# A change to a kernel

A Trainium2 kernel in raw Bass. Each change is traced through the code before it is run; then its result is given, and at the end why.

## The inputs

From the reference program:

~~~python
D_MODEL = 1024
BATCH = 1
SEQ = 512
DEPTH = 1
N_META = 16
EPS = 1e-6
DA_HEADS = 4
DA_HEAD_DIM = 64
DA_V_DIM = 2 * DA_HEAD_DIM
DA_WIDTH = DA_HEADS * DA_V_DIM
ROPE_THETA = 500000.0
ROPE_DIM = DA_HEAD_DIM // 4
Q_BLOCK = 128
GLA_HEADS = 4
GLA_DK = 64
GLA_DV = 128
GLA_WIDTH = GLA_HEADS * GLA_DV
GLA_GATE_RANK = 16
GLA_TAU = 16.0
GLA_CHUNK = 64
MIX_WIDTH = DA_WIDTH + GLA_WIDTH
IN_SIZES = (DA_HEADS * 2 * DA_HEAD_DIM, DA_HEADS * 2 * DA_HEAD_DIM, DA_WIDTH, GLA_HEADS * GLA_DK, GLA_HEADS * GLA_DK, GLA_WIDTH, GLA_WIDTH, GLA_GATE_RANK, GLA_GATE_RANK)
IN_WIDTH = sum(IN_SIZES)
PEER_HEADS = 8
PEER_NKEYS = 128
PEER_EXPERTS = PEER_NKEYS * PEER_NKEYS
PEER_KEY_DIM = 128
PEER_TOPK = 16
PEER_BLOCK = 256
POOL_WINDOWS = (2, 4, 8, 16)
N_POOL_GROUPS = 4
D_POOL = D_MODEL // 2
POOL_GROUP = D_POOL // N_POOL_GROUPS
N_HEADS = 8
D_LAT = D_MODEL // 8
N_IDX_HEADS = 8
D_IDX = 32
INDEX_SCALE = (N_IDX_HEADS ** -0.5) * (D_IDX ** -0.5)
ATTN_SCALE = D_LAT ** -0.5
def setup_inputs(seed=0):
    out = dict(first_inputs(seed))
    for name, value in second_inputs(seed + 1).items():
        if name != "x":
            out[name + "_2"] = value
    return out
def setup_inputs(seed=0):
    import zlib
    import numpy as np
    out = dict(_drawn_inputs(seed))
    spreads = {}
    factors = {'gla_norm_w': 2.697, 'b_gate_2': 8.0, 'kv_norm_g_2': 3.579}
    for name, (base, spread) in spreads.items():
        noise = np.random.default_rng([zlib.crc32(name.encode()), seed]).standard_normal(out[name].shape)
        drawn = base * np.exp(spread * noise) if base else spread * noise
        out[name] = jnp.asarray(drawn.astype(out[name].dtype))
    for name, factor in factors.items():
        out[name] = (out[name] * factor).astype(out[name].dtype)
    return out
~~~

## The kernel

This version passes the check below. Parts that the changes do not touch are left out, as marked.

~~~python
import collections
import itertools
import math
from contextlib import ExitStack
import numpy as np
import concourse.bass as bass
from concourse import mybir
F32 = mybir.dt.float32
F32R = mybir.dt.float32r
BF16 = mybir.dt.bfloat16
U32 = mybir.dt.uint32
ALU = mybir.AluOpType
ACT = mybir.ActivationFunctionType
AX = mybir.AxisListType
P = 128
D = 1024
KD = D // P
T = 512
NT = T // P
META = 16
TM = META + T
HM = TM // 2
BANK = 512
NBANK = 8
# ... lines 25 to 34 left out
GLA_HEADS, GLA_DK, GLA_DV, GLA_TAU, CHUNK, RANK = 4, 64, 128, 16.0, 64, 16
NCHUNK = T // CHUNK
CONSTS = {}
def _const_layout():
    at = 0
    for name, width in (("ident", P), ("causal", P), ("causal_fill", P), ("iota", P), ("sum_f", P + 2),
# ... lines 41 to 47 left out
def const_table():
# ... lines 49 to 57 left out
    put("ident", np.eye(P, dtype=np.float32))
# ... lines 59 to 79 left out
class Chain:
    def __init__(self, eng, sem):
        self.eng, self.sem, self.n = eng, sem, 0
        self.turn, self.per_turn = None, 0
    def __call__(self, ins):
        ins.then_inc(self.sem, 1)
        self.n += 1
        now = self.n if self.turn is None else self.n + self.turn * self.per_turn
        self.eng.wait_ge(self.sem, now)
    def loop(self, turn, per_turn):
        self.turn, self.per_turn, self.start = turn, per_turn, self.n
    def end_loop(self, turns):
        assert self.n - self.start == self.per_turn, (self.n - self.start, self.per_turn)
        self.n = self.start + self.per_turn * turns
        self.turn = None
SEMAPHORES = []
class Scope:
    def __init__(self, nc, ctx, name):
        self.nc, self.ctx, self.name = nc, ctx, name
    def sb(self, name, shape, dt=F32, side="left"):
        return self.ctx.enter_context(self.nc.sbuf_tensor(f"{self.name}_{name}", shape, dt, side=side))
    def sem(self, name):
        sem = self.nc.alloc_semaphore(f"{self.name}_{name}")
# ... lines 103 to 106 left out
class WeightRing:
    def __init__(self, s, side="left"):
        self.raw = s.sb("w_raw", [P, SLOTS, SLAB, BANK], side=side)
        self.hi = s.sb("w_hi", [P, SLOTS, SLAB, BANK], F32R, side=side)
        self.lo = s.sb("w_lo", [P, SLOTS, SLAB, BANK], F32R, side=side)
# ... lines 112 to 125 left out
    def round_hi(self, act, n, slot, turn, width=BANK, rows=SLAB):
        act.wait_ge(self.landed[slot], (turn + 1) * 16)
        act.wait_ge(self.slot_free, n + 1)
        act.activation(self.hi[:, slot, :rows, :width], self.raw[:, slot, :rows, :width], ACT.Copy)\
            .then_inc(self.hi_ready, 1)
    def take_lo(self, pool, n, slot, width=BANK, rows=SLAB):
        pool.wait_ge(self.hi_ready, n + 1)
        pool.tensor_tensor(self.lo[:, slot, :rows, :width], self.raw[:, slot, :rows, :width],
                           self.hi[:, slot, :rows, :width].bitcast(F32), ALU.subtract)\
# ... lines 135 to 146 left out
class Gemm:
    def __init__(self, s, ring, bank, name="", banks=NBANK):
        self.ring, self.bank, self.banks = ring, bank, banks
# ... lines 150 to 181 left out
    def on_sync(self, sp, b, turn=0, part=slice(None)):
        for i in range(b["slabs"])[part]:
            n = b["slab0"] + i
            self.ring.load(sp, n + turn * b["per"][0], n % SLOTS, b["slab"](i, turn))
    def on_scalar(self, act, b, turn=0, part=slice(None)):
        for i in range(b["slabs"])[part]:
            n = b["slab0"] + i
            self.ring.round_hi(act, n + turn * b["per"][0], n % SLOTS,
                               n // SLOTS + turn * (b["per"][0] // SLOTS), b["width"])
    def on_gpsimd(self, pool, b, turn=0, part=slice(None)):
        for i in range(b["slabs"])[part]:
            n = b["slab0"] + i
            self.ring.take_lo(pool, n + turn * b["per"][0], n % SLOTS, b["width"])
    def on_tensor(self, pe, b, turn=0, between=None):
        ring = self.ring
        for i in range(b["slabs"]):
            n = b["slab0"] + i
            pe.wait_ge(ring.lo_ready, n + 1 + turn * b["per"][0])
            for kk in range(SLAB):
                kt = i * SLAB + kk
                first, final = kt == 0, kt == b["ktiles"] - 1
                for j, m in enumerate(b["ms"]):
                    n_tile = b["tile0"] + j
                    if first:
                        pe.wait_ge(self.bank_free, n_tile + 1 + turn * b["per"][1])
                    frees = ring.slot_free if kk == 0 and j == 0 else None
                    out = self.bank[:, n_tile % self.banks, :]
                    wh, wl = ring.hi[:, n % SLOTS, kk, :], ring.lo[:, n % SLOTS, kk, :]
# ... lines 210 to 219 left out
            if between:
                between(i)
    def take(self, eng, b, use, turn=0):
        for j, m in enumerate(b["ms"]):
            n = b["tile0"] + j
            eng.wait_ge(self.tile_done, n + 1 + turn * b["per"][1])
            use(j, m, self.bank[:, n % self.banks, :]).then_inc(self.bank_free, 1)
class RowStats:
# ... lines 228 to 236 left out
    def on_scalar(self, act, ready):
        for t in range(self.tiles + 1):
            if t < self.tiles:
                ready(act, t)
                if t:
                    act.wait_ge(self.squared, t)
                src, n = self.tile(t)
                act.activation(self.junk[0:n, :], src, ACT.Square, accum_out=self.ss[0:n, t:t + 1])\
                    .then_inc(self.squared, 1)
            if t:
                n = self.tile(t - 1)[1]
                act.wait_ge(self.meaned, t)
                act.activation(self.root[0:n, t - 1:t], self.ss[0:n, t - 1:t], ACT.Sqrt).then_inc(self.rooted, 1)
    def on_vector(self, dve, chain, use):
        for t in range(self.tiles + 1):
            if t < self.tiles:
                n = self.tile(t)[1]
                dve.wait_ge(self.squared, t + 1)
                dve.tensor_scalar(self.ss[0:n, t:t + 1], self.ss[0:n, t:t + 1], 1.0 / self.width, EPS, ALU.mult,
                                  ALU.add).then_inc(self.meaned, 1)
            if t:
                n = self.tile(t - 1)[1]
                dve.wait_ge(self.rooted, t)
                chain(dve.reciprocal(self.rstd[0:n, t - 1:t], self.root[0:n, t - 1:t]))
                use(t - 1)
class NormColumns:
    def __init__(self, s, rows, meta, gain_col, hi, lo, ident, bank, xs=None, junk=None,
                 gain_landed=None):
        self.gain_landed = gain_landed
        self.stats = RowStats(s, rows, meta, junk=junk)
        self.meta, self.gain, self.hi, self.lo, self.ident, self.bank = meta, gain_col, hi, lo, ident, bank
        self.xs = s.sb("n_xs", [P, self.stats.tiles, D]) if xs is None else xs
        self.mtmp = s.sb("n_mtmp", [P, KD, META]) if meta is not None else None
        self.scaled, self.turned = s.sem("n_scaled"), s.sem("n_turned")
# ... lines 271 to 277 stand in the diff
        if self.gain_landed is not None:
            act.wait_ge(self.gain_landed, 16)
        for k in range(KD):
# ... lines 281 to 292 stand in the diff
            dve.wait_ge(self.hi_done, k + 1)
            dve.scalar_tensor_tensor(self.lo[:, k, self.cols], self.bank[:, k, :], self.gain[:, k:k + 1],
                                     self.hi[:, k, self.cols].bitcast(F32), ALU.mult, ALU.subtract)\
                .then_inc(self.done, 1)
        if self.meta is not None:
            dve.wait_ge(self.turned, KD + 1)
            src = self.bank[:, 0, 0:KD * META].rearrange("p (k m) -> p k m", k=KD)
            gain = self.gain[:, :].unsqueeze(2).to_broadcast([P, KD, META])
            chain(dve.tensor_tensor(self.mtmp[:, :, :], src, gain, ALU.mult))
            hi = self.hi[:, :, 0:META]
            chain(dve.tensor_copy(hi, self.mtmp[:, :, :]))
            dve.tensor_tensor(self.lo[:, :, 0:META], self.mtmp[:, :, :], hi.bitcast(F32), ALU.subtract)\
                .then_inc(self.done, 1)
    def total(self):
        return KD + (self.meta is not None)
    def on_tensor(self, pe):
        for t in range(NT):
            pe.wait_ge(self.scaled, t + 1)
            for k in range(KD):
                last = pe.transpose(self.bank[:, k, t * P:(t + 1) * P], self.xs[:, t, k * P:(k + 1) * P],
                                    self.ident)
                if t == NT - 1:
                    last.then_inc(self.turned, 1)
        if self.meta is not None:
            pe.wait_ge(self.scaled, NT + 1)
            pe.wait_ge(self.done, 1)
            for k in range(KD):
                last = pe.transpose(self.bank[:, 0, k * META:(k + 1) * META],
                                    self.xs[0:META, NT, k * P:(k + 1) * P], self.ident[0:META, 0:META])
            last.then_inc(self.turned, 1)
def phase_project_1(nc, bank, const, io, life):
    with ExitStack() as ctx:
# ... lines 325 to 328 left out
        xh, xl = s.sb("xh", [P, KD, TM], F32R), s.sb("xl", [P, KD, TM], F32R)
        gain = s.sb("gain", [P, KD])
# ... lines 331 to 338 left out
        c_landed, g_landed = s.sem("const_landed"), s.sem("gain_landed")
# ... lines 340 to 344 left out
        S = {n: s.sem(n) for n in names}
        ident = const[:, CONSTS["ident"][0]:CONSTS["ident"][1]]
        with ExitStack() as first:
            f = Scope(nc, first, "pn")
            h, junk = f.sb("h", [P, NT + 1, D]), f.sb("junk", [P, D])
            norm = NormColumns(f, h[:, 0:NT, :], h[0:META, NT, :], gain, xh, xl, ident, bank, xs=h, junk=junk,
                               gain_landed=g_landed)
# ... lines 352 to 367 left out
        def rows(kt, m):
            c = slice(META + m * P, META + (m + 1) * P) if m >= 0 else slice(0, P)
            return xh[:, kt, c], xl[:, kt, c]
        def columns(kt, half):
            c = slice(half * HM, (half + 1) * HM)
            return xh[:, kt, c], xl[:, kt, c]
        def part(kind, c0, width, meta, dst, dst_meta, f0=0):
            return dict(kind=kind, slab=lambda i, turn: weight_slab(io["w_in"], i, c0, width), width=width,
# ... lines 376 to 389 left out
        def _(sp):
            sp.dma_start(gain[:, :], io["ln1_w"]).then_inc(g_landed, 16)
# ... lines 392 to 407 left out
        def _(pool):
# ... lines 409 to 412 left out
        def _(act):
            slabs = iter(range(SLOTS - 1, gr_b["slab0"] + gr_b["slabs"]))
            def round_to(slab):
                for n in slabs:
                    b, i = blocks[n * SLAB // KD], n % (KD // SLAB)
                    gemm.on_scalar(act, b, 0, slice(i, i + 1))
                    if n == slab:
                        return
            norm.on_scalar(act, lambda e, t: e.wait_ge(x_landed[t], 16),
                           lambda: gemm.on_scalar(act, blocks[0], 0, AHEAD))
# ... lines 423 to 430 left out
            for g in range(4):
                act.wait_ge(S["b_done"], g + 1)
                at_end = CHUNK - 1 if g < 2 else 0
                act.activation(ends[:, g, :], bank[:, SIDE + 1 + g % 2, :]
                               .rearrange("p (c i) -> p c i", i=CHUNK)[:, :, at_end], ACT.Copy)
# ... lines 436 to 446 left out
            for g in range(4):
                act.wait_ge(S["k_turned"], g + 1)
                act.activation(ksT[:, g, :, :].rearrange("p t c -> p (t c)"), bank[:, SIDE + 1 + g % 2, :], ACT.Copy)\
                    .then_inc(S["k_taken"], 1)
            act.wait_ge(S["k_turned"], 5)
            act.activation(kmT[:, :], bank[0:META, SIDE + 1, 0:GK], ACT.Copy).then_inc(S["k_taken"], 1)
            act.wait_ge(S["decayed"], 1)
            for i in range(4):
                round_to(v_b["slab0"] + i + 2)
                if i == 0:
                    act.wait_ge(S["kv_done"], 1)
                    for m in range(2):
                        last = act.activation(st[:, m, 0, :], bank[:, SIDE, m * GLA_DV:(m + 1) * GLA_DV], ACT.Copy,
                                              scale=decay_m[:, m:m + 1])
                    last.then_inc(S["kv_taken"], 1)
                for n in (2 * i, 2 * i + 1):
                    d, cp, half = chunk_units[n]
                    act.wait_ge(S["kv_done"], n + 2)
                    for j in range(2):
                        for m in range(2):
# ... lines 467 to 470 left out
                            last = act.activation(st[:, g, to, :],
                                                  bank[:, SIDE + (n + 1) % 3, (j * 2 + m) * GLA_DV:(j * 2 + m + 1) * GLA_DV],
                                                  ACT.Copy, scale=decay[:, g, ch:ch + 1])
# ... lines 474 to 476 left out
        def _(pe):
            ring.open_slots(pe)
            pe.wait_ge(c_landed, 16)
            norm.on_tensor(pe)
            pe.wait_ge(norm.done, norm.total())
# ... lines 482 to 485 left out
            for t, n in tiles:
                if t >= 2:
                    pe.wait_ge(S["y_taken"], t - 1)
                cols = slice(META + t * P, META + (t + 1) * P) if t < NT else slice(0, META)
                pe.matmul(bank[0:n, SIDE + 1 + t % 2, :], L["zT"][rows96, 0, cols], w2[rows96, :], start=True, stop=True)\
# ... lines 491 to 515 left out
            for g in range(4):
# ... lines 517 to 519 left out
                for t in range(NT):
                    last = pe.transpose(bank[:, SIDE + 1 + g % 2, t * P:(t + 1) * P], ks[:, g, t * P:(t + 1) * P], ident)
# ... lines 522 to 524 left out
            for m in range(2):
                last = pe.transpose(bank[0:META, SIDE + 1, m * P:(m + 1) * P], km[:, m, :], ident)
            last.then_inc(S["k_turned"], 1)
            def within_chunks(t):
# ... lines 529 to 532 left out
                for d in range(2):
                    for hd in range(GLA_HEADS):
                        g, hp = 2 * d + hd // 2, hd % 2
                        r = slice(hp * GLA_DK, (hp + 1) * GLA_DK)
                        cols = slice((2 * d + hd // 2) * P, (2 * d + hd // 2 + 1) * P)
                        last = pe.matmul(bank[:, SIDE + 1 + hp, cols], ks[r, g, t * P:(t + 1) * P],
                                         qs[r, g, t * P:(t + 1) * P], start=True, stop=True)
                last.then_inc(S["a_done"], 1)
            gemm.on_tensor(pe, k_b, between=within_chunks)
# ... lines 542 to 571 left out
            gemm.on_tensor(pe, v_b, between=states_after)
            def outputs(u):
# ... lines 574 to 580 left out
                for m in range(2):
                    hd = 2 * m + hp
                    r = slice(hp * GLA_DK, (hp + 1) * GLA_DK)
                    cols = slice(m * GLA_DV, (m + 1) * GLA_DV)
                    pe.matmul(bank[:, b, cols], at[:, t, (hp * 2 + m) * P:(hp * 2 + m + 1) * P],
                              L["gv"][:, t, hd * GLA_DV:(hd + 1) * GLA_DV], start=True, stop=False,
                              skip_group_check=True)
                    for cp in range(2):
                        ch = 2 * t + cp
                        out = bank[cp * CHUNK:(cp + 1) * CHUNK, b, cols]
# ... lines 591 to 601 left out
            gemm.on_tensor(pe, gr_b, between=outputs_after)
        @block.vector
        def _(dve):
# ... lines 605 to 609 left out
            norm.on_vector(dve, chain)
# ... lines 611 to 715 left out
def phase_diff_attention(nc, bank, const, io, life):
    with ExitStack() as ctx:
# ... lines 718 to 727 left out
        nmax, total, inv = s.sb("nmax", [P, 4]), s.sb("total", [P, 4]), s.sb("inv", [P, 4])
# ... lines 729 to 739 left out
        ident = const[:, CONSTS["ident"][0]:CONSTS["ident"][1]]
# ... lines 741 to 748 left out
        def _(sp):
# ... lines 750 to 753 left out
        def _(act):
# ... lines 755 to 762 left out
            for r in range(len(turns) + 3):
                if r >= 3:
# ... lines 765 to 768 left out
                    act.activation(aTm[:, e % 2, :], bank[0:META, M_BANK, 0:P], ACT.Copy)
                    act.activation(aT[:, e % 2, :], bank[:, W_BANK + e % 2, :], ACT.Copy).then_inc(aT_ready, 1)
                if r < len(turns):
                    for c in range(2):
# ... lines 773 to 776 left out
                        act.activation(p[:, r % 2, c, :], scores_of(r, c), ACT.Exp,
                                       bias=nmax[:, u % 4:u % 4 + 1], accum_out=total[:, u % 4:u % 4 + 1])\
                            .then_inc(exped, 1)
        @block.tensor
        def _(pe):
            def columns(n, src):
                if n >= 4:
                    pe.wait_ge(cols_ready, n - 3)
                for t in range(NT):
                    last = pe.transpose(bank[:, n % 4, t * P:(t + 1) * P], src(t), ident)
# ... lines 787 to 791 left out
            for hd in range(DA_HEADS):
                last = pe.transpose(bank[:, 4, hd * META:(hd + 1) * META], km[:, hd * P:(hd + 1) * P],
                                    ident[0:META, 0:META])
            last.then_inc(tp, 1)
            pe.wait_ge(cols_ready, 2 * DA_HEADS + 1)
            for r in range(len(turns) + 3):
# ... lines 798 to 809 left out
                if 2 <= r <= len(turns) + 1:
# ... lines 811 to 813 left out
                    pe.transpose(bank[0:META, M_BANK, 0:P], a[:, e % 2, 0:META], ident)
                    for kt in range(NT):
                        last = pe.transpose(bank[:, W_BANK + e % 2, kt * P:(kt + 1) * P],
                                            a[:, e % 2, META + kt * P:META + (kt + 1) * P], ident)
# ... lines 818 to 831 left out
        def _(dve):
# ... lines 833 to 877 left out
            for r in range(len(turns) + 4):
# ... lines 879 to 882 left out
                if 1 <= r <= len(turns):
# ... lines 884 to 888 left out
                    chain(dve.reciprocal(inv[:, o:o + 2], total[:, o:o + 2]))
# ... lines 890 to 896 left out
class TurnColumns:
    def __init__(self, s, source, hi, lo, ident, bank, name="t_"):
        self.source, self.hi, self.lo, self.ident, self.bank = source, hi, lo, ident, bank
        self.turned, self.hi_done, self.done = s.sem(name + "turned"), s.sem(name + "hi"), s.sem(name + "done")
    def on_tensor(self, pe, ks):
        for k in ks:
            for t in range(NT):
                last = pe.transpose(self.bank[:, k, t * P:(t + 1) * P], self.source(k, t), self.ident)
            last.then_inc(self.turned, 1)
    def on_scalar(self, act, ks):
        for k in ks:
            act.wait_ge(self.turned, k + 1)
            act.activation(self.hi[:, k, :], self.bank[:, k, :], ACT.Copy).then_inc(self.hi_done, 1)
    def on_vector(self, dve, ks):
        for k in ks:
            dve.wait_ge(self.hi_done, k + 1)
            dve.tensor_tensor(self.lo[:, k, :], self.bank[:, k, :], self.hi[:, k, :].bitcast(F32), ALU.subtract)\
                .then_inc(self.done, 1)
PEER_H, PEER_KEYS, PEER_K = 8, 128, 16
HP = 2 * PEER_H
def phase_mix_out(nc, bank, const, io, life):
    dead = list(SEMAPHORES)
    SEMAPHORES.clear()
    with ExitStack() as ctx:
        s = Scope(nc, ctx, "mo")
        mix, mix_g, h = life["mix"], life["mix_g"], life["h"]
        xh, xl = s.sb("xh", [P, KD, T], F32R), s.sb("xl", [P, KD, T], F32R)
# ... lines 924 to 933 left out
        ident = const[:, CONSTS["ident"][0]:CONSTS["ident"][1]]
# ... lines 935 to 939 left out
        turn = TurnColumns(s, source, xh, xl, ident, bank)
        def part(c0):
            return dict(kind="rows", slab=lambda i, _: weight_slab(io["w_out"], (i + HALF_K // SLAB) % (KD // SLAB), c0),
                        width=BANK, ktiles=KD, x=lambda kt, m: (xh[:, kt, m * P:(m + 1) * P], xl[:, kt, m * P:(m + 1) * P]),
# ... lines 944 to 947 left out
        def _(sp):
# ... lines 949 to 954 left out
        def _(pool):
# ... lines 956 to 960 left out
        def _(act):
# ... lines 962 to 964 left out
            turn.on_scalar(act, first)
            act.wait_ge(mean, 1)
            act.activation(root[:, :], ss[:, :], ACT.Sqrt).then_inc(rooted, 1)
            gemm.on_scalar(act, blocks[0], 0, AHEAD)
            turn.on_scalar(act, second)
            gemm.on_scalar(act, blocks[0], 0, REST)
            gemm.on_scalar(act, blocks[1])
        @block.tensor
        def _(pe):
            ring.open_slots(pe)
            turn.on_tensor(pe, first)
            pe.wait_ge(turn.done, HALF_K)
            def turn_rest(i):
                if i == 1:
                    pe.wait_ge(weighed, 1)
                    turn.on_tensor(pe, second)
                    pe.wait_ge(turn.done, KD)
            gemm.on_tensor(pe, blocks[0], between=turn_rest)
            gemm.on_tensor(pe, blocks[1])
        @block.vector
        def _(dve):
            chain = Chain(dve, vec)
            gemm.open_banks(dve)
            turn.on_vector(dve, first)
# ... lines 989 to 1001 left out
            turn.on_vector(dve, second)
# ... lines 1003 to 1026 left out
def place(nc, name, at, shape, dt=F32):
    with ExitStack() as over:
        if at:
            over.enter_context(nc.sbuf_tensor(f"below_{name}", [P, at], F32))
        return over.enter_context(nc.sbuf_tensor(name, shape, dt))
Programs = collections.namedtuple("Programs", "sync gpsimd scalar tensor vector ahead between")
def phase_peer(nc, bank, const, io, life):
    with ExitStack() as ctx:
        s = Scope(nc, ctx, "pe")
        h = life["h"]
        K, B = PEER_K, HP // 4
        G = NT * 2
        NB = PEER_KEYS
        stream = expert_stream()
        N, DOWN = len(stream), len(stream) - NB
        TURN, SPREAD_FROM, PER_STEP = 54, 56, 2
        SPREAD_END = SPREAD_FROM + SPREADS // PER_STEP
        table = nc.dram_tensor("scratch_gates", (SLICES, P, PEER_KEYS, SLICE_TOKENS), F32, kind="Internal").ap()
        sums = nc.dram_tensor("scratch_sums", (PEER_KEYS, P, SCATTERED), F32, kind="Internal").ap()
        cells = sums.rearrange("n j (t one) -> (n j t) one", one=1)
        hidden = nc.dram_tensor("scratch_hidden", (PEER_KEYS, P, T), F32, kind="Internal").ap()
        ident = const[:, CONSTS["ident"][0]:CONSTS["ident"][1]]
        iota = const[:, CONSTS["iota"][0]:CONSTS["iota"][1]]
        v_rows = place(nc, "pe_v_rows", 0, [P, ROW_SLOTS, D])
        xh, xl = s.sb("xh", [P, KD, T], F32R), s.sb("xl", [P, KD, T], F32R)
# ... lines 1052 to 1060 left out
        with ExitStack() as first:
            f = Scope(nc, first, "pp")
            gain = f.sb("gain", [P, KD])
# ... lines 1064 to 1069 left out
            bs, bp = f.sb("bs", [P, 2, G, K]), f.sb("bp", [P, G, K], U32)
            spot = f.sb("place", [P, 2, G, K], U32)
            placef = f.sb("placef", [P, 2, G, K])
            hot = f.sb("hot", [P, 2, G, K, K])
            tsum = f.sb("tsum", [P, G])
            zeros = f.sb("zeros", [P, SCATTERED])
            gain_landed = s.sem("gain_landed")
            norm = NormColumns(f, h, None, gain, xh, xl, ident, bank, gain_landed=gain_landed)
        with ExitStack() as second:
            f = Scope(nc, second, "pg")
            slices = f.sb("slices", [P, 2, PEER_KEYS, SLICE_TOKENS])
            hot1, hot2 = f.sb("hot1", [P, 4, SPREAD, P]), f.sb("hot2", [P, 4, SPREAD, P])
        a_in, gate = s.sb("a_in", [P, 4, DENSE]), s.sb("gate", [P, 2, SLICES, QUAD, SLICE_TOKENS])
        added_gate = s.sb("added_gate", [P, 2, QUAD, SCATTERED])
# ... lines 1084 to 1089 left out
        S = {n: s.sem(n) for n in names}
        a_fetched = [s.sem(f"a_fetched{k}") for k in range(2)]
        added = [s.sem(f"added{t}") for t in range(1, NT - 1)]
        row_landed = [s.sem(f"row_landed{k}") for k in range(ROW_SLOTS)]
        gate_landed = [s.sem(f"gate_landed{k}") for k in range(2)]
        w_landed = [s.sem(f"w_landed{k}") for k in range(RAW)]
        a_stored, a_landed = ([s.sem(f"{n}{k}") for k in range(4)] for n in ("a_stored", "a_landed"))
        slice_stored = [s.sem(f"slice_stored{k}") for k in range(2)]
        G_BANK, A_BANK, S_BANK = 0, 4, 6
        def spreads_after(i):
            k = i - SPREAD_FROM
            return range(PER_STEP * k, PER_STEP * (k + 1)) if 0 <= k < SPREADS // PER_STEP else ()
        def macs_in(n):
            return [r for r in range(PICKS) if MACS_FROM + r * (NB - 4 - MACS_FROM) // PICKS == n]
        def wait_slices(engine):
# ... lines 1105 to 1110 left out
        def on_sync(sp):
# ... lines 1112 to 1146 left out
            sp.dma_start(gain[:, :], io["ln2_w"]).then_inc(gain_landed, 16)
# ... lines 1148 to 1224 left out
        def on_scalar(act):
            def split_hi(i):
                act.wait_ge(w_landed[i % RAW], 16 * (i // RAW + 1))
                if i >= RING:
                    act.wait_ge(S["item_done"], i - RING + 1)
                act.activation(wh[:, i % RING, :], raw[:, i % RAW, :], ACT.Copy).then_inc(S["w_hi"], 1)
            def take_item(i):
                kind, n = stream[i]
                act.wait_ge(S["item_done"], i + 1)
                if kind == "query":
                    if n >= 2:
                        act.wait_ge(S["scored"], n - 1)
                    act.activation(qT[:, n % 2, :], bank[:, A_BANK + i % 2, :], ACT.Copy).then_inc(S["taken"], 1)
                else:
                    if n >= 4:
                        act.wait_ge(a_stored[n % 4], 16 * (n // 4))
                    act.activation(a_out[:, n % 4, :], bank[:, A_BANK + i % 2, :], ACT.Gelu).then_inc(S["taken"], 1)
            def take_scores(n):
# ... lines 1243 to 1246 left out
                act.activation(sc[:, b % 2, :, :].rearrange("p (t i) k -> p t i k", i=4)[:, :, i, :],
                               bank[:, S_BANK + n % 2, :].rearrange("p (t k) -> p t k", t=NT), ACT.Copy)\
# ... lines 1249 to 1252 left out
            def take_spread(g):
# ... lines 1254 to 1257 left out
                act.activation(slices[:, piece % 2, :, n:n + SPREAD].rearrange("p i n -> p n i"),
                               bank[:, G_BANK + g % 4, :].rearrange("p (n i) -> p n i", n=SPREAD), ACT.Copy)\
                    .then_inc(S["spread_taken"], 1)
            def split_hidden(n):
                act.wait_ge(S["gated"], n + 1)
                if n >= 4:
                    act.wait_ge(S["item_done"], DOWN + n - 3)
# ... lines 1265 to 1271 stand in the diff
                if i < DOWN:
                    take_item(i)
                if 0 < i and stream[i - 1][0] == "query":
# ... lines 1275 to 1282 left out
        def on_tensor(pe):
            def across(i):
                k, r = i % 2, i % RING
                pe.wait_ge(S["w_lo"], i + 1)
                if i >= 2:
# ... lines 1288 to 1293 stand in the diff
            def scores(n):
                pe.wait_ge(S["taken"], [i for i, e in enumerate(stream) if e == ("query", n)][0] + 1)
                if n == 0:
                    pe.wait_ge(S["keys_landed"], 16)
                if n >= 2:
                    pe.wait_ge(S["score_taken"], n - 1)
                for t in range(NT):
                    last = pe.matmul(bank[:, S_BANK + n % 2, t * P:(t + 1) * P], qT[:, n % 2, t * P:(t + 1) * P],
                                     keys[:, n, :], start=True, stop=True)
                last.then_inc(S["scored"], 1)
            def turn_picks():
                pe.wait_ge(S["picked"], B)
                pe.wait_ge(S["hot_used"], B)
                for j in range(3):
                    last = pe.transpose(bank[:, G_BANK + j, 0:P], pick[:, NT - 1, j, :], ident)
                last.then_inc(S["turned"], 1)
            def spread(g):
# ... lines 1311 to 1313 left out
                for j in range(SPREAD):
                    last = pe.matmul(bank[:, G_BANK + g % 4, j * P:(j + 1) * P], hot2[:, g % 4, j, :],
                                     hot1[:, g % 4, j, :], start=True, stop=True)
                last.then_inc(S["spread"], 1)
            def products(n, d):
                i, rows, half = DOWN + n, slice(d // 2 * P, (d // 2 + 1) * P), slice(d % 2 * BANK, (d % 2 + 1) * BANK)
# ... lines 1320 to 1326 stand in the diff
                    scores(stream[i - 1][1])
                if i == TURN:
                    turn_picks()
                for g in spreads_after(i):
# ... lines 1331 to 1343 left out
        def on_vector(dve, ahead, between):
            chain = Chain(dve, S["vector_steps"])
            made = itertools.count()
            def split_lo():
# ... lines 1348 to 1351 left out
            def best_16(groups, values, scores, index, between):
                for half in (slice(0, 8), slice(8, K)):
                    for g in range(groups):
                        last = dve.max(scores(g)[:, half], values(g))
                    between()
# ... lines 1357 to 1359 left out
                    if half.start == 0:
                        between()
# ... lines 1362 to 1364 left out
                    between()
# ... lines 1366 to 1376 left out
            def number_lanes():
                dve.tensor_tensor(cell_f[:, 0, :], ident, iota, ALU.mult)
# ... lines 1379 to 1394 left out
            def pick_batch(b):
                values, best = sc[:, b % 2, :, :], bs[:, b % 2, :, :]
                dve.wait_ge(S["score_taken"], 4 * (b + 1))
                best_16(NT * 4, lambda g: values[:, g, :], lambda g: ts[:, g, :], lambda g: ti[:, g, :], split_lo)
# ... lines 1399 to 1403 left out
                split_lo()
                turn = itertools.count()
                best_16(G, lambda g: cand[:, g, :, :].rearrange("p a b -> p (a b)"), lambda g: best[:, g, :],
                        lambda g: bp[:, g, :], lambda: split_lo() if next(turn) % 2 else None)
# ... lines 1408 to 1413 left out
                split_lo()
# ... lines 1415 to 1426 left out
                split_lo()
# ... lines 1428 to 1453 left out
            def mac(r):
                dve.wait_ge(row_landed[r % ROW_SLOTS], 16 * (r // ROW_SLOTS + 1))
                got, h_r = v_rows[:, r % ROW_SLOTS, :], h_own[:, r:r + 1]
                if r == 0:
                    last = dve.tensor_scalar(acc[:, :], got, h_r, None, ALU.mult)
                else:
# ... lines 1460 to 1467 stand in the diff
                pick_batch(b)
            at = 7 + 10 * B
            for _ in range(at, TURN):
                split_lo()
            finish(B - 1)
            for _ in range(TURN, SPREAD_FROM):
                split_lo()
            dve.wait_ge(S["turned"], 1)
            dve.tensor_copy(keyT[:, :, :], bank[:, G_BANK:G_BANK + 2, 0:P])
            dve.tensor_copy(gateT[:, :], bank[:, G_BANK + 2, 0:P]).then_inc(S["keys_ready"], 1)
            dve.wait_ge(S["keys_ready"], 1)
            find_cells(B - 1)
            for i in range(SPREAD_FROM - 2, N):
# ... lines 1481 to 1483 left out
                if i + 2 < N:
                    split_lo()
# ... lines 1486 to 1496 left out
            for d, b in enumerate(VALUE_BANKS):
# ... lines 1498 to 1500 left out
                if d >= 2:
                    dve.wait_ge(S["rows_added"], d + 1)
                    between(dve, d)
        life["acc"], life["macs"], life["rows_added"] = acc, S["macs"], S["rows_added"]
        life["gated"] = S["gated"]
        return Programs(on_sync, on_gpsimd, on_scalar, on_tensor, on_vector, None, None)
# ... lines 1507 to 1534 left out
class SecondPlan:
    def __init__(self):
# ... lines 1537 to 1540 left out
        self.banks, self.before = {}, {}
        holder, turn = {}, 0
        for i, (kind, n) in enumerate(items):
# ... lines 1544 to 1551 left out
            else:
# ... lines 1553 to 1555 left out
                else:
                    self.banks[i] = [(turn + k) % 4 for k in range(1 + two)]
                    turn += 1 + two
# ... lines 1559 to 1570 left out
def phase_second(nc, bank, io, life):
    with ExitStack() as ctx:
# ... lines 1573 to 1578 left out
        X = KD * TM
        B = 2 * X
        HOME = CONST_W
        ENDS = HOME + 31952
        xh, xl = over("xh", 0, [P, KD, TM], F32R), over("xl", X, [P, KD, TM], F32R)
        xs = over("xs", B + 4096, [P, NT + 1, D])
# ... lines 1585 to 1601 left out
        ph, pl = (over(f"pool_{n}", B + 12480 + k * 2048, [P, POOL_GROUPS, T], F32R)
                  for k, n in enumerate(("hi", "lo")))
        vh, vl = (over(f"conv_{n}", B + 20672 + k * 2048, [P, POOL_GROUPS, T], F32R)
                  for k, n in enumerate(("hi", "lo")))
# ... lines 1606 to 1618 left out
        gain, gain_2, b_gate = s.sb("gain", [P, KD]), s.sb("gain_2", [P, KD]), s.sb("b_gate", [P, 3 * KD])
# ... lines 1620 to 1622 left out
        mx, total = s.sb("mx", [P, 2]), s.sb("total", [P, 3])
# ... lines 1624 to 1636 left out
        S = {n: s.sem(n) for n in names}
        w_landed = [s.sem(f"w_landed{k}") for k in range(RAW)]
        taken_by = {"act": S["act_taken"], "dve": S["dve_taken"]}
        ident = const[:, CONSTS["ident"][0]:CONSTS["ident"][1]]
# ... lines 1641 to 1646 left out
        norm_2 = NormColumns(Scope(nc, ctx, "s2b"), h, None, gain_2, fh, fl, ident, bank, xs_2, junk_2)
# ... lines 1648 to 1663 left out
        def columns_of(kind):
# ... lines 1665 to 1672 left out
            return xh, xl, META
        def width(i):
            return KD * IDX_H if items[i][0] == "weigh" else D
        def on_sync(sp):
# ... lines 1677 to 1708 left out
            sp.dma_start(gain[:, :], io["norm1_g"]).then_inc(S["gains_landed"], 16)
# ... lines 1710 to 1732 left out
        def on_gpsimd(pool):
# ... lines 1734 to 1753 left out
            for g in range(POOL_GROUPS):
                src, lo = u[:, g, :], 0
                for j in range(g + 1):
                    dst, step = sums[:, j % 2, :], 1 << j
                    lo += step
                    chain(pool.tensor_tensor(dst[:, lo:TM], src[:, lo:TM], src[:, lo - step:TM - step], ALU.add))
# ... lines 1760 to 1776 left out
        def on_scalar(act):
            def split_hi(i):
                act.wait_ge(w_landed[i % RAW], 16 * (i // RAW + 1))
                if i >= RING:
                    act.wait_ge(S["item_done"], i - RING + 1)
                act.activation(wh[:, i % RING, 0:width(i)], raw[:, i % RAW, 0:width(i)], ACT.Copy)\
                    .then_inc(S["w_hi"], 1)
            def take(i):
# ... lines 1785 to 1797 left out
                elif kind == "weigh":
                    act.activation(wiT[:, :], got[0:IDX_H, :], ACT.Copy).then_inc(S["act_taken"], 1)
                else:
# ... lines 1801 to 1805 left out
                    if len(banks) == 2:
                        act.activation(dst[:, 0:HM], got[:, 0:HM], ACT.Copy)
                        act.activation(dst[:, HM:TM], bank[:, banks[1], 0:HM], ACT.Copy).then_inc(S["act_taken"], 1)
                    else:
                        act.activation(dst, got, ACT.Copy).then_inc(S["act_taken"], 1)
# ... lines 1811 to 1818 left out
            def attend(n):
                if n >= 4:
# ... lines 1821 to 1823 left out
                    act.activation(oh[:, hd, t * P:(t + 1) * P], bank[:, O_BANK, 0:P], ACT.Copy)\
# ... lines 1825 to 1834 left out
                if n < NP:
# ... lines 1836 to 1839 left out
                    act.activation(p[:, n % 3, 0:seen(t)], masked[:, n % 2, 0:seen(t)], ACT.Exp,
                                   bias=mx[:, n % 2:n % 2 + 1], scale=ATTN_SCALE,
                                   accum_out=total[:, n % 3:n % 3 + 1]).then_inc(S["exped"], 1)
# ... lines 1843 to 1877 left out
            for k in range(KD):
                act.wait_ge(S["x_turned"], k + 1)
                act.activation(xh[:, k, tokens], bank[:, k, :], ACT.Copy, scale=gain[:, k:k + 1]).then_inc(S["x_hi"], 1)
            act.wait_ge(S["small_landed"], 16 * 5)
            for i in range(N):
# ... lines 1883 to 1891 left out
                if i == at["q", 1]:
                    c_stats.on_scalar(act, lambda e, t: e.wait_ge(S["c_rows"], 1))
                if i == at["q", 4]:
                    act.wait_ge(S["c_back"], 1)
                    act.activation(cT[:, META:TM], bank[:, C_BANK, :], ACT.Copy)
                    act.activation(cT[:, 0:META], bank[:, M_BANK, 0:META], ACT.Copy).then_inc(S["c_ready"], 1)
# ... lines 1898 to 1903 left out
                if i == at["yb", 0]:
                    act.wait_ge(S["conv_done"], 1)
                    act.wait_ge(S["o_lo"], NP)
                    act.activation(vh[:, :, :], conv, ACT.Copy).then_inc(S["conv_hi"], 1)
                if kind == "yc":
                    for d in (2 * n, 2 * n + 1):
                        act.wait_ge(S["summed_c"], d + 1)
                        act.activation(mh[:, d, :], m_sum[:, d, :], ACT.Copy).then_inc(S["m_hi"], 1)
                if (kind, n) == ("wo", 7):
                    norm_2.on_scalar(act, lambda e, t: e.wait_ge(S["h_done"], t + 1))
                if kind == "up":
                    act.wait_ge(S["hidden"], n + 1)
                    act.activation(ah[:, n, :], hid[:, n % 2, :], ACT.Copy).then_inc(S["a_hi"], 1)
            last_stats.on_scalar(act, lambda e, t: e.wait_ge(S["h_done"], NT + t + 1))
        def on_tensor(pe):
# ... lines 1919 to 2027 left out
            for i in range(N):
# ... lines 2029 to 2035 left out
                if (kind, n) == ("silu", 0):
                    pe.wait_ge(S["dve_taken"], plan.count[at["wo", 7]])
                    norm_2.on_tensor(pe)
                    pe.wait_ge(norm_2.done, norm_2.total())
# ... lines 2040 to 2058 left out
                if i == at["q", 3]:
# ... lines 2060 to 2062 left out
                    pe.transpose(bank[:, M_BANK, 0:META], cm[:, :], ident[0:META, 0:META]).then_inc(S["c_back"], 1)
# ... lines 2064 to 2084 left out
        def on_vector(dve):
# ... lines 2086 to 2128 left out
            def attend(n):
                if n >= 4:
                    e = n - 4
                    t, hd = pairs[e]
                    cols = slice(t * P, (t + 1) * P)
# ... lines 2134 to 2220 left out
            for k in range(KD):
                dve.wait_ge(S["x_hi"], k + 1)
                dve.scalar_tensor_tensor(xl[:, k, tokens], bank[:, k, :], gain[:, k:k + 1],
                                         xh[:, k, tokens].bitcast(F32), ALU.mult, ALU.subtract).then_inc(S["x_done"], 1)
            dve.wait_ge(S["rooted_m"], 1)
            chain(dve.reciprocal(rstd_m[:, :], root_m[:, :]))
            dve.tensor_scalar(xs[0:META, NT, :], hm[:, :], rstd_m[:, :], None, ALU.mult).then_inc(S["scaled_m"], 1)
# ... lines 2228 to 2296 left out
def program(nc, io):
    SEMAPHORES.clear()
    with ExitStack() as whole:
        bank = whole.enter_context(nc.psum_tensor("bank", [P, NBANK, BANK], F32))
# ... lines 2301 to 2303 left out
        with nc.Block() as block:
            @block.gpsimd
            def _(pool):
# ... lines 2307 to 2309 left out
            def _(sp):
# ... lines 2311 to 2313 left out
            def _(pool):
# ... lines 2315 to 2317 left out
            def _(act):
# ... lines 2319 to 2321 left out
            def _(pe):
# ... lines 2323 to 2325 left out
            def _(dve):
# ... lines 2327 to 2403 left out
~~~

## The check

Each version is built for the chip and then run in the instruction-level simulator with its race detector on. The run must end, and the outputs must be finite and agree with the reference within bounds. A version can fail by a data race, a semaphore race, a deadlock, NaN or inf, wrong values, a read of memory that it has not written, or a refusal by the build. The simulator fills memory that was never written with NaN and refuses most reads of bytes that still belong to an earlier tile.

## Change 1, to the kernel above

~~~diff
--- before.py
+++ after.py
@@ -271,7 +271,7 @@
         self.hi_done, self.done = s.sem("n_hi"), s.sem("n_done")
         off = META if meta is not None else 0
         self.cols = slice(off, off + T)
-    def on_scalar(self, act, ready, between=None):
+    def on_scalar(self, act, ready, between=None, after_1=None):
         self.stats.on_scalar(act, ready)
         if between:
             between()
@@ -281,12 +281,16 @@
             act.wait_ge(self.turned, k + 1)
             act.activation(self.hi[:, k, self.cols], self.bank[:, k, :], ACT.Copy,
                            scale=self.gain[:, k:k + 1]).then_inc(self.hi_done, 1)
-    def on_vector(self, dve, chain):
+            if k == 1 and after_1:
+                after_1()
+    def on_vector(self, dve, chain, between=None):
         def scale(t):
             src, n = self.stats.tile(t)
             dve.tensor_scalar(self.xs[0:n, t, :], src, self.stats.rstd[0:n, t:t + 1], None, ALU.mult)\
                 .then_inc(self.scaled, 1)
         self.stats.on_vector(dve, chain, scale)
+        if between:
+            between()
         if self.gain_landed is not None:
             dve.wait_ge(self.gain_landed, 16)
         for k in range(KD):
@@ -1265,7 +1269,7 @@
                 else:
                     wait_slices(act)
                 act.activation(hh[:, n % 4, :], a_in[:, n % 4, :], ACT.Copy).then_inc(S["h_hi"], 1)
-            norm.on_scalar(act, lambda e, t: None, lambda: (split_hi(0), split_hi(1)))
+            norm.on_scalar(act, lambda e, t: None, lambda: split_hi(0), lambda: split_hi(1))
             for i in range(N):
                 if i + 2 < N:
                     split_hi(i + 2)
@@ -1288,6 +1292,8 @@
                     pe.wait_ge(S["taken"], i - 1)
                 for kt in range(KD):
                     c = slice(kt * P, (kt + 1) * P)
+                    if i == 0:
+                        pe.wait_ge(norm.done, kt + 1)
                     last = split_products(pe, bank[:, A_BANK + k, :], (wh[:, r, c], wl[:, r, c]),
                                           (xh[:, kt, :], xl[:, kt, :]), kt == 0, kt == KD - 1)
                 last.then_inc(S["item_done"], 1)
@@ -1320,7 +1326,6 @@
                 return split_products(pe, bank[:, VALUE_BANKS[d], :], (hh[:, n % 4, rows], hl[:, n % 4, rows]),
                                       (wh[:, i % RING, half], wl[:, i % RING, half]), n == 0, n == NB - 1)
             norm.on_tensor(pe)
-            pe.wait_ge(norm.done, norm.total())
             for i in range(DOWN):
                 across(i)
                 if 0 < i and stream[i - 1][0] == "query":
@@ -1460,8 +1465,8 @@
                     dve.wait_ge(S["macs"], r)
                     last = dve.scalar_tensor_tensor(acc[:, :], got, h_r, acc[:, :], ALU.mult, ALU.add)
                 last.then_inc(S["macs"], 1)
-            norm.on_vector(dve, chain)
-            for _ in range(7):
+            norm.on_vector(dve, chain, split_lo)
+            for _ in range(6):
                 split_lo()
             number_lanes()
             for b in range(B):
~~~

### Trace

1. The diff, hunk by hunk.
 - `NormColumns.on_scalar` gains the parameter `after_1`.
 - The ACT column loop calls `after_1()` after column `k == 1`. `on_vector` gains `between`, called after the statistics and before the column loop.
 - `phase_peer` on ACT: `split_hi(0)` stays before the columns, and `split_hi(1)` moves behind column 1. This touches `wh`, `raw`, `w_landed` and `S["w_hi"]`.
 - `across` on PE: for item 0, each `kt` waits for `norm.done >= kt + 1`. This touches `xh`, `xl` and PSUM bank `A_BANK + k`.
 - `on_tensor`: `pe.wait_ge(norm.done, norm.total())` goes.
 - `on_vector` in `phase_peer`: one `split_lo` moves ahead of the norm columns, and the loop of 7 becomes 6.

2. New parameters and other callers. `after_1=None` and `between=None` are guarded by `if k == 1 and after_1` and `if between`. The calls in `phase_project_1` and `phase_second` pass neither, so their instruction streams stay the same. No new name is read without a value.

3. Can ACT and DVE now wait on each other for ever? ACT runs the statistics, then `split_hi(0)`, which waits for `w_landed[0] >= 16` and raises `w_hi` to 1. Then come columns 0 and 1, `split_hi(1)` (`w_hi` 2), and columns 2 to 7. DVE runs the statistics, one `split_lo`, then columns 0 to 7, then six more `split_lo`. The body of `split_lo` is left out. By its role its first call needs item 0's high part, which ACT supplies before any column and which depends on no DVE column. DVE's second `split_lo` follows column 7, by which time ACT has passed column 1 and `split_hi(1)`. The number of early `split_lo` calls is 1 + 6 = 7, as before, so `at = 7 + 10 * B` still counts rightly. No cycle appears among the printed lines.

4. Does PE's early start close a cycle? `norm.on_tensor(pe)` has issued all `NT * KD` = 32 transposes, and the eight of `t == NT - 1` raise `turned`, before `across(0)` begins. ACT's columns need only `turned >= k + 1` and `gain_landed`. PE's `S["w_lo"] >= 1` comes from DVE's early `split_lo`, and `norm.done` climbs 1 to 8 without anything from PE's matmuls. So PE gets through.

5. Operand data in SBUF. At `kt` the matmuls read `xh[:, kt, :]` and `xl[:, kt, :]`. DVE's column `kt` first has `dve.wait_ge(self.hi_done, k + 1)`, and its `lo` instruction increments `self.done`. Thus `norm.done >= kt + 1` covers both DVE's `xl` write and, through `hi_done`, ACT's `xh` write. DVE's queue is strict FIFO, with each increment attached to the instruction that writes, so the count stands for columns 0 to `kt`. For `kt` = 0, 1, 4 and 7 the thresholds are 1, 2, 5 and 8. With `meta` None, `cols` is 0 to 512, the full width of `xh` here. The reads are ordered.

6. What else did the removed wait protect? `norm.total()` is `KD + 0` = 8 here. Holding PE until 8 meant that DVE had finished its last read of the norm's PSUM banks, and through `hi_done` ACT had too. The norm receives the whole `bank`, and its column `k` lives in `self.bank[:, k, :]`. With `KD` = 8 and `NBANK` = 8, the columns fill banks 0 to 7, each with four transposes of 128 columns, or 512 fp32, the full 2 KiB.

7. Which bank does `across(0)` write? Its lines are `k, r = i % 2, i % RING` and the output `bank[:, A_BANK + k, :]`, with `G_BANK, A_BANK, S_BANK = 0, 4, 6`. For `i = 0`, `k = 0`, so the output is bank 4, all 512 columns. That is also where column 4 of the norm waits to be read. Item 1 would use bank 5.

8. Does any wait hold the first matmul until column 4 has been taken? Before the `kt = 0` matmuls PE has waited for `S["w_lo"] >= 1` and `norm.done >= 1`. The guard `if i >= 2: ... pe.wait_ge(S["taken"], i - 1)` does not apply to item 0. `norm.done >= 1` says that DVE has read bank 0, and that ACT has finished column 0. It says nothing of column 4. The body of `split_products` is left out, but it receives operands and start and stop flags; the waits printed around it name only the values above. `w_lo >= 1` follows the early `split_lo`, which precedes every DVE column, so it no longer implies anything about the columns either.

9. Run by hand. ACT finishes column 0, `hi_done` = 1; DVE does column 0, `done` = 1. PE passes and issues the `kt = 0` products into bank 4 with the flag `kt == 0` true. Meanwhile ACT does column 1, then `split_hi(1)`, which may even await a DMA through `w_landed[1 % RAW]`, then columns 2, 3 and 4. ACT's column 4 is `act.activation(self.hi[:, 4, self.cols], self.bank[:, 4, :], ...)`, a read of bank 4, and DVE's column 4 reads it again in `scalar_tensor_tensor`. Nothing orders either read against PE's writes at `kt` = 0 to 3. Only the wait before `kt = 4`, `norm.done >= 5`, comes after both reads, and by then four groups of products are already issued into the bank.

10. Could engine queue order close it? PE, ACT and DVE are separate queues. The Trainium skill, in its PSUM page, says that two different engines touching one bank and quadrant at once raise a collision rather than being arbitrated, and asks for semaphores by bank and quadrant. There is no such semaphore here before `kt = 4`. The same lines also endanger the data: a matmul with the first flag overwrites column 4's transpose, so `xh[:, 4]` and `xl[:, 4]` would be split from product values, and every later projection would use them. That is finite but wrong, and follows from the same unordered pair.

11. The remaining banks. `across(1)` writes bank 5 only after `across(0)`'s last wait has been `norm.done >= 8`, so all norm reads are over by then; the same holds for score banks 6 and 7 and spread banks 0 to 3. The fault is confined to bank 4 at `kt` = 0 to 3.

12. Buffers of the moved splits. `split_hi(1)` moves later on ACT and `split_lo` for item 0 earlier on DVE. `wh` and `wl` slot 0 are first used by item 0, so no earlier reader is overtaken. The placement of `wl` is among the lines left out, and nothing is concluded from it.

13. Weighing. The unordered pair in bank 4, PE's writes against ACT's and DVE's reads of column 4, stands on every run, since no semaphore path joins them. The race detector should meet it before outputs are compared; wrong values would be the second symptom. No deadlock or NaN is in view. The forecast is a data race.

Verdict before the run: it fails with a data race (chance of passing: 3 in 100).

### Result

The version failed with a data race.

~~~text
PsumBankConflict: PSUM bank conflict (core 0): PE WRITE(bank) and the earlier Activation READ(bank) both use PSUM bank 4, partitions 0-31, and nothing orders them: the earlier instruction is Activation instruction #205 and engine PE is only synchronized with Activation instructions through #200.
Prior Instruction I-6716 : ACT Activation wait:S[pp_n_turned]>=5 out=[dt.float32r@pe_xh_set+2048:[[4096, 128], [1, 512]]] in=[dt.float32@bank_set+2048:[[4096, 128], [1, 512]], 0, dt.float32@pp_gain_set+4:[[8, 128], [1, 1]], 0] func=ActivationFunctionType.Copy  update:S[pp_n_hi]++1
Current Instruction I-9712 :  PE Matmult wait:S[pp_n_done]>=1 out=[dt.float32@bank_set+2048:[[4096, 128], [1, 512]]] in=[dt.float32r@pe_xh_set:[[4096, 128], [1, 512]], dt.float32r@pe_wh_set:[[3072, 128], [1, 128]]] start_tensor_calc=True stop_tensor_calc=False tile_size=(128, 128) tile_position=(0, 0) 
~~~

## Trying a fix

Steps 7 to 9 found this: PE's `pp_n_done` >= 1 admits its matmul to bank 4 before Activation #205, column 4 (`pp_n_turned` >= 5), is ordered. Offset 2048 is 4 * 512. Threshold `A_BANK + 1` = 5 is needed at `kt` 0 to 3.

~~~diff
--- before.py
+++ after.py
@@ -1294,5 +1294,5 @@
                     c = slice(kt * P, (kt + 1) * P)
                     if i == 0:
-                        pe.wait_ge(norm.done, kt + 1)
+                        pe.wait_ge(norm.done, max(kt, A_BANK) + 1)
                     last = split_products(pe, bank[:, A_BANK + k, :], (wh[:, r, c], wl[:, r, c]),
                                           (xh[:, kt, :], xl[:, kt, :]), kt == 0, kt == KD - 1)
~~~

The thresholds become 5 at `kt` 0 to 4, then 6, 7 and 8. Count 5 follows DVE's column 4 and, through `hi_done`, ACT's, so both reads of bank 4 precede PE's first write. Neither engine needs item 0's products for its columns, so no cycle arises. The remaining risk is the left-out placement of `wl`, which the early `split_lo` now writes before the columns; a hidden race there seems unlikely. Chance of passing: 89 in 100.

The patched version passed the check.

The run confirms that waiting for `norm.done` at 5 before item 0's first product cures the race, and that no deadlock or hidden race stood behind it in the simulator; it was not run on a chip. The products at `kt` 0 to 3 lose their overlap with columns 1 to 4; products at `kt` 0 to 6 may still overlap columns among 5 to 7 that their waits do not cover. Another bank for item 0 would also need a matching read in `take_item`.

## Why change 1 failed

The deciding rule is that engines are kept apart per PSUM bank and quadrant, as the Trainium skill's PSUM page and the message have it. Before the change `pe.wait_ge(norm.done, norm.total())` kept these lines in order. By that page a run on a chip would be harmed when the accesses overlap: a collision raises an error, and the colliding reads mostly return wrong data. Without an overlap, a product that lands before the reads still does the harm of step 10.

The trace in hindsight. Steps 7 and 8 decided it and hold. The message confirms the PE and ACT pair; DVE's read in step 9 was not named, and the overwritten values of step 10 were not shown by the run. Steps 3 and 8 rested in part on the left-out bodies of `split_lo` and `split_products`. The printed wait on the first matmul agrees with step 8, and the patched version's pass agrees with step 3's finding of no cycle. Step 11's order also holds in the patched version, whose last printed wait in `across(0)` is still `norm.done >= 8`.

To carry over. When one wait for a whole total is split into per-column waits, list the PSUM banks it also kept free, and check that the first write into each bank waits for the column that lives there.
